# A change to a kernel

A Trainium2 kernel in Tile. Each change is traced through the code before it is run; then its result is given, and at the end why.

## The inputs

From the reference program:

~~~python
D_MODEL = 1024
BATCH = 1
SEQ = 512
DEPTH = 1
LN_EPS = 1e-5
RMS_EPS = 1e-6
GLA_HEADS = 4
GLA_DK = D_MODEL // 2
GLA_DV = D_MODEL
GLA_HK = GLA_DK // GLA_HEADS
GLA_HV = GLA_DV // GLA_HEADS
GLA_GATE_RANK = 16
GLA_TAU = 16.0
GLA_CHUNK = 64
MLA_HEADS = 8
MLA_Q_RANK = 384
MLA_KV_RANK = 256
MLA_NOPE = 128
MLA_ROPE = 64
MLA_V = 128
MLA_QK = MLA_NOPE + MLA_ROPE
ROPE_THETA = 10000.0
Q_BLOCK = 128
D_FF = 4 * D_MODEL
N_BRANCH = 2
DEEPNORM_ALPHA = (2.0 * DEPTH) ** 0.25
DEEPNORM_BETA = (8.0 * DEPTH) ** -0.25
IN_SPLITS = (GLA_DK, GLA_DK, GLA_DV, GLA_DV, GLA_GATE_RANK, MLA_Q_RANK, MLA_KV_RANK + MLA_ROPE, N_BRANCH * D_MODEL)
D_IN = sum(IN_SPLITS)
kernel_name = 'hybrid_gla_mla_deepnorm_block'
~~~

The reference program's inputs, by name, type and shape:

~~~text
x: float32 [1, 512, 1024]
positions: int32 [1, 512]
ln_in_g: float32 [1024]
ln_in_b: float32 [1024]
w_in: float32 [1, 1024, 5840]
w_gla_a2: float32 [1, 16, 512]
b_gla_a2: float32 [1, 512]
gla_norm_g: float32 [1, 1024]
w_o_gla: float32 [1, 1024, 1024]
q_a_norm_g: float32 [1, 384]
w_q_b: float32 [1, 384, 1536]
kv_a_norm_g: float32 [1, 256]
w_kv_b: float32 [1, 256, 2048]
w_o_mla: float32 [1, 1024, 1024]
b_gate: float32 [1, 2048]
w_out: float32 [1, 1024, 1024]
ln1_g: float32 [1, 1024]
ln1_b: float32 [1, 1024]
w_ff1: float32 [1, 1024, 4096]
w_ff2: float32 [1, 4096, 1024]
ln2_g: float32 [1, 1024]
ln2_b: float32 [1, 1024]
~~~

## The kernel

This version passes the check below.

~~~python
import math
from contextlib import ExitStack
import numpy as np
import concourse.bass as bass
import concourse.tile as tile
from concourse import mybir
from concourse._compat import with_exitstack
F32 = mybir.dt.float32
F32R = mybir.dt.float32r
BF = mybir.dt.bfloat16
I32 = mybir.dt.int32
U8 = mybir.dt.uint8
AF = mybir.ActivationFunctionType
ALU = mybir.AluOpType
AX = mybir.AxisListType
P = 128
T = 512
D = 1024
NT = T // P
NK = D // P
LN_EPS = 1e-5
RMS_EPS = 1e-6
GH = 4
HV = 256
MH = 8
QR = 384
KVR = 256
NOPE = 128
ROPE = 64
HQ = NOPE + ROPE
DFF = 4 * D
ALPHA = 2.0 ** 0.25
C_Q, C_K, C_V, C_R, C_A, C_G = 0, 512, 1024, 2048, 3072, 3792
LAT = 720
LQ = 16
LKV = 400
LKR = 656
MAGIC = 12582912.0
TWO_PI_1 = 6.28125
TWO_PI_2 = 0.0019350051879882812
TWO_PI_3 = 2.0 * math.pi - TWO_PI_1 - TWO_PI_2
PI_F = float(np.nextafter(np.float32(math.pi), np.float32(0.0)))
LEVELS = (1, 2, 4, 8, 16, 32, 64)
PACK_A = P + 2 * NK
PACK_B = 3 + 2 + NK + GH + 2 * NK + 2 * NK + P + 32
@with_exitstack
def tile_hybrid_block(ctx: ExitStack, tc: tile.TileContext, I, out, dbg=None):
    nc = tc.nc
    dbg = dbg or {}
    consts = ctx.enter_context(tc.tile_pool(name="consts", bufs=1))
    pa = ctx.enter_context(tc.tile_pool(name="pa", bufs=32))
    pb = ctx.enter_context(tc.tile_pool(name="pb", bufs=22))
    sm = ctx.enter_context(tc.tile_pool(name="sm", bufs=4))
    pm = ctx.enter_context(tc.tile_pool(name="pm", bufs=4, space=bass.MemoryType.PSUM))
    px = ctx.enter_context(tc.tile_pool(name="px", bufs=4, space=bass.MemoryType.PSUM))
    uid = [0]
    def nm(s):
        uid[0] += 1
        return f"{s}_{uid[0]}"
    TAG_C = ('h0', 'qn', 'PT1', 'res', 'bc', 'T1', 'T2')
    TAG_W = {'wraw': 3, 'whi': 2, 'wlo': 2}
    def A(shape, dt=F32, n="a"):
        tag, bufs = ("C", 8) if n in TAG_C else (n, TAG_W[n]) if n in TAG_W else ("A", 24)
        return pa.tile(shape, dt, tag=tag, bufs=bufs, name=nm(n))
    def B(shape, dt=F32, n="b"):
        return pb.tile(shape, dt, tag="B", name=nm(n))
    def S(shape, dt=F32, n="s"):
        return sm.tile(shape, dt, tag=n, name=nm(n))
    def MM(n="mm"):
        return pm.tile([P, T], F32, tag="mm", name=nm(n))
    def PX(shape=(P, T), dt=F32, n="px"):
        return px.tile(list(shape), dt, tag="px", name=nm(n))
    def f(ap):
        return ap.bitcast(F32)
    act = nc.scalar.activation
    vtt = nc.vector.tensor_tensor
    vts = nc.vector.tensor_scalar
    stt = nc.vector.scalar_tensor_tensor
    gtt = nc.gpsimd.tensor_tensor
    mm = nc.tensor.matmul
    def bcast_row(name):
        t = A([P, D], F32, "bc")
        src = I[name]
        nc.scalar.dma_start(t, bass.AP(tensor=src.tensor, offset=src.offset, ap=[[0, P], [1, D]]))
        return t
    def split(src, hi, lo, scale=None):
        if scale is None:
            act(hi, src, AF.Copy)
            return vtt(lo, src, f(hi), op=ALU.subtract)
        else:
            act(hi, src, AF.Copy, scale=scale)
            return stt(lo, src, scale, f(hi), op0=ALU.mult, op1=ALU.subtract)
    ca = consts.tile([P, PACK_A], F32, name="ca")
    nc.scalar.dma_start(ca, I["c_pack_a"])
    xt = []
    def load_x(*tts):
        for tt in tts:
            t = A([P, D], F32, "x")
            for c in (slice(0, T), slice(T, D)) if tt < 2 else (slice(0, D),):
                nc.sync.dma_start(t[:, c], I["x"][tt * P:(tt + 1) * P, c])
            xt.append(t)
    load_x(0, 1)
    ident = ca[:, 0:P]
    g_in = ca[:, P:P + NK]
    b_in = ca[:, P + NK:P + 2 * NK]
    mhalf = consts.tile([P, 8], F32, name="mhalf")
    nc.vector.memset(mhalf, -0.5)
    identr = consts.tile([P, P], F32R, name="identr")
    cmask = consts.tile([P, T], F32, name="cmask")
    stream = []
    st = {"dma": 0, "spl": 0, "gates": ()}
    DMA_AHEAD, SPLIT_AHEAD = 2, 1
    def plan(name, c0, n, k_lo=0, k_hi=None, heads=None, res=False, per=2):
        w = I[name]
        K = w.shape[0] // P
        k_hi = K if k_hi is None else k_hi
        idx = []
        for k0 in range(k_lo, k_hi, per):
            nk = min(per, k_hi - k0)
            if heads is None:
                src = w.rearrange("(k p) n -> p k n", p=P)
                dmas = [(slice(0, nk), src[:, k0:k0 + nk, c0:c0 + n], None)]
            else:
                hw, h0, nh = heads
                src = w.rearrange("(k p) (h c) -> p k h c", p=P, c=hw)
                cw = n // nh
                dmas = [(kk, src[:, k0 + kk, h0:h0 + nh, c0:c0 + cw], cw) for kk in range(nk)]
            idx.append(len(stream))
            stream.append({"dmas": dmas, "nk": nk, "n": n, "res": res})
        return {"idx": idx, "nk": k_hi - k_lo, "per": per}
    def pump(i):
        while st["dma"] < min(len(stream), i + 1 + DMA_AHEAD):
            e = stream[st["dma"]]
            st["dma"] += 1
            if "src" in e:
                continue
            raw = A([P, e["nk"], T * 2 // e["nk"]], F32, "wraw")
            for sl, src, cw in e["dmas"]:
                dst = raw[:, sl, :e["n"]]
                if cw is not None:
                    dst = dst.rearrange("p (h c) -> p h c", c=cw)
                nc.sync.dma_start(dst, src)
            e["raw"] = raw
        while st["spl"] < min(len(stream), i + 2 + SPLIT_AHEAD):
            e = stream[st["spl"]]
            if st["spl"] > i + e.get("ahead", SPLIT_AHEAD) and not e["res"]:
                break
            nk, n = e["nk"], e["n"]
            hi, lo = [A([P, nk, T * 2 // nk], F32R, w) for w in HOME["a" if e["res"] else e.get("home", "w")]]
            raw = e["src"]() if "src" in e else e.pop("raw")
            with ExitStack() as gates:
                for g in st["gates"]:
                    gates.enter_context(tc.issue_after(g.ins))
                st["ins"] = act(hi[:, :nk, :n], raw[:, :nk, :n], AF.Copy)
                vtt(lo[:, :nk, :n], raw[:, :nk, :n], f(hi[:, :nk, :n]), op=ALU.subtract)
            st["gates"] = ()
            e["w"] = (hi, lo)
            st["spl"] += 1
    def weights(pl, k):
        per = pl["per"]
        i = pl["idx"][k // per]
        pump(i)
        hi, lo = stream[i]["w"]
        return hi[:, k % per, :], lo[:, k % per, :]
    active = []
    def spawn(g):
        active.append(g)
        return g
    def step(g):
        try:
            next(g)
        except StopIteration:
            active.remove(g)
    WID = [2]
    def tick(width):
        for g in list(active[:width or WID[0]]):
            step(g)
    def finish(*gs):
        while any(g in active for g in gs):
            for g in list(active):
                if g in gs:
                    step(g)
    def part(x, i, c):
        return x[i][:, c] if isinstance(x, tuple) else x[:, i, c]
    def gemm_fm(pl, xs, n, evac, width=None, toks=slice(0, T), accs=None, guard=None):
        na = n // P
        accs = accs or [MM() for _ in range(na)]
        for k in range(pl["nk"]):
            hi, lo = weights(pl, k)
            xh, xl = part(xs[k], 0, toks), part(xs[k], 1, toks)
            first, last = k == 0, k == pl["nk"] - 1
            for a in range(na):
                c = slice(a * P, (a + 1) * P)
                o = accs[a][:, toks]
                mm(o, hi[:, c], xh, start=first, stop=False)
                mm(o, hi[:, c], xl, start=False, stop=False)
                mm(o, lo[:, c], xh, start=False, stop=last)
            if not last:
                tick(width)
        if guard:
            guard()
        if evac is not None:
            for a in range(na):
                evac(a, accs[a])
                if a == na // 2 - 1:
                    pump(pl["idx"][-1] + 1)
        tick(width)
        return accs
    def gemm_tm(pls, xs, n, evac, width=None, tts=range(NT), guard=None, ks=None, accs=None, new=None, fine=False):
        accs = {} if accs is None else accs
        share = n <= 256 and len(pls) == 1 and len(tts) == NT
        nk = pls[0]["nk"]
        for k in ks or range(nk):
            ws = [weights(pl, k) for pl in pls]
            first, last = k == 0, k == nk - 1
            for tt in tts:
                c = slice(tt * P, (tt + 1) * P)
                xh, xl = xs[k][:, 0, c], xs[k][:, 1, c]
                for j, (hi, lo) in enumerate(ws):
                    if first:
                        if share and tt % 2:
                            accs[tt, j] = accs[tt - 1, j][:, 256:]
                        else:
                            accs[tt, j] = (new or MM)()
                    o = accs[tt, j][:, :n]
                    opens = first and not (share and tt % 2)
                    mm(o, xh, hi[:, :n], start=opens, stop=False, skip_group_check=share)
                    mm(o, xh, lo[:, :n], start=False, stop=False, skip_group_check=share)
                    mm(o, xl, hi[:, :n], start=False, stop=last, skip_group_check=share)
                if fine:
                    tick(width)
            if not last and not fine:
                tick(width)
        if evac is None:
            return accs
        if guard:
            guard()
        todo = [(tt, j) for tt in tts for j in range(len(pls))]
        for i, (tt, j) in enumerate(todo):
            evac(tt, j, accs[tt, j])
            if i == len(todo) // 2 - 1:
                pump(pls[-1]["idx"][-1] + 1)
        tick(width)
    half = LAT // 2
    PL = {}
    for i in range(2):
        PL["lat", i] = plan("w_in", C_A + i * half, half, res=True)
    PL["q"] = plan("w_in", C_Q, T)
    PL["k"] = plan("w_in", C_K, T)
    for hp in range(2):
        PL["v", hp] = plan("w_in", C_V + hp * T, T)
        PL["r", hp] = plan("w_in", C_R + hp * T, T)
    def plan_qr(g):
        PL["qr", g] = plan("w_q_b", NOPE, 4 * ROPE, heads=(HQ, 4 * g, 4), per=4)
    for br in range(2):
        for mb in range(2):
            PL["g", br, mb] = plan("w_in", C_G + br * D + mb * T, T)
        plan_qr(br)
    def plan_pair(pr):
        PL["qn", pr] = plan("w_q_b", 0, 2 * P, heads=(HQ, 2 * pr, 2))
        PL["kn", pr] = plan("w_kv_b", 0, 2 * P, heads=(2 * P, 2 * pr, 2))
        PL["mv", pr] = plan("w_kv_b", P, 2 * P, heads=(2 * P, 2 * pr, 2))
    PL["yg", 0] = plan("w_o_gla", 0, T)
    plan_pair(0)
    PL["yg", 1] = plan("w_o_gla", T, T)
    plan_pair(1)
    plan_pair(2)
    plan_pair(3)
    for mb in range(2):
        PL["ym", mb] = plan("w_o_mla", mb * T, T)
    def plan_zip(key, specs):
        pls = [{"idx": [], "nk": 8, "per": 2} for _ in specs]
        for k0 in range(0, 8, 2):
            for j, (name, c0, kb, res) in enumerate(specs):
                pls[j]["idx"] += plan(name, c0, T, kb + k0, kb + k0 + 2, res=res)["idx"]
        PL[key] = pls
    plan_zip("out", [("w_out", 0, 0, True), ("w_out", T, 0, True)])
    FC = 4
    F1 = [((0, 4), (4, 2), (6, 2))] + [tuple((b, 2) for b in range(0, 8, 2))] * 3
    HOMES = "wwrawarawawawa"
    HOME = {"w": ("whi", "wlo"), "r": ("wraw", "wraw"), "a": ("xh", "xl")}
    WIN = (("11", 0, 0), ("21", 0, 1), ("11", 1, 0), ("21", 1, 1), ("T1", 0, 2), ("T1", 1, 2), ("T2", 0, 3), ("T2", 1, 3),
           ("T4", 0, 4), ("T4", 1, 4), ("22", 0, 5), ("22", 1, 5), ("T3", 0, 6), ("T3", 1, 6))
    def win_items(ci):
        return WIN if ci < FC - 1 else WIN[:8] + WIN[10:12] + WIN[8:10] + WIN[12:]
    fb = 0
    for ci in range(FC):
        nb = 8
        for b, w in F1[ci]:
            PL["f1", ci, b] = plan("w_ff1", (fb + b) * P, w * P, res=(ci == 0 and b == 0), per=8 // w)
        PL["f2", ci] = []
        for n, (op, hf, _) in enumerate(win_items(ci)):
            PL["f2", ci].append(len(stream))
            stream.append({"src": lambda q=(ci, op, hf): WQ[q], "nk": 2, "n": T, "res": False,
                           "ahead": 2, "home": "r" if ci == FC - 1 and n == 12 else HOMES[n]})
        fb += nb
    def ln_rows(src, dst, mv, on_act=False):
        bst = S([P, 2, 6], F32, "bst")
        for j in range(2):
            with ExitStack() as after:
                if j and "nmr" in st:
                    after.enter_context(tc.issue_after(st.pop("nmr").ins))
                nc.vector.bn_stats(bst[:, j, :], src[:, j * T:(j + 1) * T])
        nc.vector.bn_aggr(mv, bst)
        vts(mv[:, 1:2], mv[:, 1:2], LN_EPS, None, op0=ALU.add)
        st["pow"] = gtt(mv[:, 1:2], mv[:, 1:2], mhalf[:, 0:1], op=ALU.pow)
        if on_act:
            nmr = S([P, 1], F32, "nmr")
            st["nmr"] = stt(nmr, mv[:, 0:1], -1.0, mv[:, 1:2], op0=ALU.mult, op1=ALU.mult)
            act(dst, src, AF.Identity, scale=mv[:, 1:2], bias=nmr)
        else:
            vts(dst, src, mv[:, 0:1], mv[:, 1:2], op0=ALU.subtract, op1=ALU.mult)
    def ln_transpose(rows, g, b, outs, hf, alt=False, n="h0"):
        tk = slice(hf * 256, (hf + 1) * 256)
        for k in range(NK):
            if len(outs) <= k:
                outs.append(A([P, 2, T], F32R, n) if n == "h0" else (B([P, T], F32R, n), B([P, T], F32R, n)))
            p = MM() if alt and k in (4, 5) else PX()
            for i in range(2):
                nc.tensor.transpose(p[:, i * P:(i + 1) * P], rows[2 * hf + i][:, k * P:(k + 1) * P], ident)
            tmp = B([P, 256], F32, "lnt")
            hi, lo = part(outs[k], 0, tk), part(outs[k], 1, tk)
            ha = act(hi, p[:, :256], AF.Identity, scale=g[:, k:k + 1], bias=b[:, k:k + 1])
            if k % 2 and (alt or n == "h1"):
                act(tmp, p[:, :256], AF.Identity, scale=g[:, k:k + 1], bias=b[:, k:k + 1])
            else:
                vts(tmp, p[:, :256], g[:, k:k + 1], b[:, k:k + 1], op0=ALU.mult, op1=ALU.add)
            hd = (gtt if alt and k % 2 else vtt)(lo, tmp, f(hi), op=ALU.subtract)
            if n == "h1":
                st["ln"] = (ha, hd)
            yield hd
    mvin = consts.tile([P, NT, 2], F32, name="mvin")
    hT = []
    def ln_in0():
        for tt in range(2):
            ln_rows(xt[tt], xt[tt], mvin[:, tt, :], on_act=tt == 0)
        yield from ln_transpose(xt, g_in, b_in, hT, 0, alt=True)
    pump(-1)
    last_in = list(ln_in0())[4]
    act(identr, ident, AF.Copy)
    cb = consts.tile([P, PACK_B], F32, name="cb")
    nc.scalar.dma_start(cb, I["c_pack_b"])
    cut = np.cumsum([0, 3, 2, NK, GH, 2 * NK, NK, NK, P, 32]).tolist()
    qag, kvg, glg, bga, bgt, ln1g, ln1b, neg, invf = [cb[:, cut[i]:cut[i + 1]] for i in range(9)]
    posi = consts.tile([P, NT], I32, name="posi")
    nc.scalar.dma_start(posi, I["positions"].rearrange("(t p) -> p t", p=P))
    nl = len(LEVELS)
    lmask = cmask.bitcast(U8)[:, :nl * 256].rearrange("p (l o u i) -> p l o u i", l=nl, o=2, u=2)
    lmi = A([P, 2, len(LEVELS), 64], I32, "lmi")
    nc.scalar.dma_start(lmi[:, 0], I["c_lmask"])
    wa2 = B([80, T], F32, "wa2")
    nc.gpsimd.memset(wa2, 0.0)
    for i in range(3):
        nc.scalar.dma_start(wa2[32 * i:32 * i + 16, :], I["w_gla_a2"])
    hbg = consts.tile([P, 2 * NK], F32, name="hbg")
    cs2 = consts.tile([P, NT, ROPE], F32, name="cs2")
    sn2 = consts.tile([P, NT, ROPE], F32, name="sn2")
    def prep():
        with tc.issue_after(st["pow"].ins):
            nc.gpsimd.memset(lmi[:, 1], 0)
        for li, s in enumerate(LEVELS):
            nc.gpsimd.dma_start(lmi[s:, 1, li], I["c_lmask"][:P - s, li])
        with tc.issue_after(last_in.ins):
            vts(hbg, bgt, 0.5, None, op0=ALU.mult)
        posf = consts.tile([P, NT], F32, name="posf")
        with tc.issue_after(last_in.ins):
            nc.vector.tensor_copy(posf, posi)
        ang = B([P, NT, 32], F32, "ang")
        for tt in range(NT):
            vts(ang[:, tt, :], invf, posf[:, tt:tt + 1], None, op0=ALU.mult)
        yield
        angs = []
        for sh in (0.0, 0.25):
            kq = B([P, NT, 32], F32, "kq")
            vts(kq, ang, 1.0 / (2.0 * math.pi), sh, op0=ALU.mult, op1=ALU.add)
            vts(kq, kq, MAGIC, None, op0=ALU.add)
            vts(kq, kq, MAGIC, None, op0=ALU.subtract)
            r = B([P, NT, 32], F32, "rr")
            stt(r, kq, -TWO_PI_1, ang, op0=ALU.mult, op1=ALU.add)
            stt(r, kq, -TWO_PI_2, r, op0=ALU.mult, op1=ALU.add)
            stt(r, kq, -TWO_PI_3, r, op0=ALU.mult, op1=ALU.add)
            vts(r, r, sh * 2.0 * math.pi, PI_F, op0=ALU.add, op1=ALU.min)
            vts(r, r, -PI_F, None, op0=ALU.max)
            angs.append(r)
            yield
        act(sn2[:, :, 32:], angs[0], AF.Sin)
        act(cs2[:, :, :32], angs[1], AF.Sin)
        nc.vector.tensor_copy(cs2[:, :, 32:], cs2[:, :, :32])
        vts(sn2[:, :, :32], sn2[:, :, 32:], -1.0, None, op0=ALU.mult)
        yield
    def rope(src, cs, sn, dst, tmp, tmp2):
        vtt(tmp, src, cs, op=ALU.mult)
        vtt(tmp2[..., 0:32], src[..., 32:64], sn[..., 0:32], op=ALU.mult)
        vtt(tmp2[..., 32:64], src[..., 0:32], sn[..., 32:64], op=ALU.mult)
        gtt(dst, tmp, tmp2, op=ALU.add)
    lat = [None] * NT
    def ev_lat(i):
        def e(a, j, ps):
            if lat[a] is None:
                lat[a] = A([P, LAT], F32, "lat")
            if (a + i) % 2 == 0:
                nc.vector.tensor_copy(lat[a][:, i * half:(i + 1) * half], ps[:, :half])
            else:
                act(lat[a][:, i * half:(i + 1) * half], ps[:, :half], AF.Copy)
        return e
    QK = [None] * GH
    def ev_q(a, ps):
        QK[a] = A([P, 2, T], F32, "qk")
        act(QK[a][:, 1, :], ps, AF.Copy, scale=P ** -0.5)
    def ev_k(a, ps):
        nc.vector.tensor_copy(QK[a][:, 0, :], ps)
    qlT, ckT, GL, KKs = [], [], [], []
    aT = B([80, T], F32R, "aT")
    wa = B([80, T], F32R, "wa")
    def rms_T(c0, n, g, outs):
        ss = S([P, NT], F32, "ss")
        for tt in range(NT):
            j = B([P, T], F32, "sqj")
            with tc.issue_after(st["ins"].ins):
                act(j[:, :n], lat[tt][:, c0:c0 + n], AF.Square, accum_out=ss[:, tt:tt + 1])
        vts(ss, ss, 1.0 / n, RMS_EPS, op0=ALU.mult, op1=ALU.add)
        rs = S([P, NT], F32, "rs")
        gtt(rs, ss, mhalf[:, :NT], op=ALU.pow)
        yield
        for tt in range(NT):
            vts(lat[tt][:, c0:c0 + n], lat[tt][:, c0:c0 + n], rs[:, tt:tt + 1], None, op0=ALU.mult)
        yield
        for k in range(n // P):
            p = PX()
            for tt in range(NT):
                nc.tensor.transpose(p[:, tt * P:(tt + 1) * P], lat[tt][:, c0 + k * P:c0 + (k + 1) * P], ident)
            yield
            o = A([P, 2, T], F32R, "latT")
            split(p, o[:, 0, :], o[:, 1, :], scale=g[:, k:k + 1])
            outs.append(o)
    t_ln = [None]
    def latents():
        p = PX()
        for tt in range(NT):
            nc.tensor.transpose(p[:16, tt * P:(tt + 1) * P], lat[tt][:, 0:16], ident)
        act(wa, wa2, AF.Copy)
        vtt(wa[64:80], wa2[64:80], f(wa[64:80]), op=ALU.subtract)
        act(aT, wa2, AF.Copy, scale=0.0)
        yield
        for i in (0, 2):
            act(aT[32 * i:32 * i + 16], p[:16, :], AF.Copy)
        at = B([16, T], F32, "at")
        vtt(at, p[:16, :], f(aT[0:16]), op=ALU.subtract)
        nc.vector.tensor_copy(aT[32:48], at)
        yield
        azs = []
        for h in range(GH):
            z = PX()
            mm(z, wa[:, h * P:(h + 1) * P], aT, start=True, stop=True)
            az = B([P, T], F32, "az")
            last = act(az, z, AF.Abs, bias=bga[:, h:h + 1])
            g = B([P, T], F32, "g")
            vts(g, z, bga[:, h:h + 1], 0.0, op0=ALU.add, op1=ALU.min)
            azs.append(az)
            GL.append(g)
            if h % 2 == 1:
                yield
        with tc.issue_after(last.ins):
            for h in range(GH):
                last = act(azs[h], azs[h], AF.Exp, scale=-1.0)
        yield
        with tc.issue_after(last.ins):
            for h in range(GH):
                last = act(azs[h], azs[h], AF.Ln, bias=1.0)
        t_ln[0] = last
        for h in range(GH):
            gtt(GL[h], GL[h], azs[h], op=ALU.subtract)
        yield
    def latents2():
        yield from rms_T(LQ, QR, qag, qlT)
        yield from rms_T(LKV, KVR, kvg, ckT)
        kr = B([P, NT, ROPE], F32, "kr")
        kt1 = B([P, NT, ROPE], F32, "kt1")
        kt2 = B([P, NT, ROPE], F32, "kt2")
        for tt in range(NT):
            rope(lat[tt][:, LKR:LKR + ROPE], cs2[:, tt, :], sn2[:, tt, :], kr[:, tt, :], kt1[:, tt, :], kt2[:, tt, :])
        yield
        krh = B([P, NT, 2, ROPE], F32R, "krh")
        krl = B([P, NT, 2, ROPE], F32R, "krl")
        nc.gpsimd.memset(f(krl[:, :, 1, :]), 0.0)
        for i in range(2):
            act(krh[:, :, i, :], kr, AF.Copy)
        vtt(krl[:, :, 0, :], kr, f(krh[:, :, 0, :]), op=ALU.subtract)
        yield
        KK = A([P, 2, T], F32R, "KK")
        p = PX(dt=F32R)
        for tt in range(NT):
            nc.tensor.transpose(p[:, tt * P:(tt + 1) * P], krh[:, tt].rearrange("p a b -> p (a b)"), identr)
        act(KK[:, 0, :], f(p), AF.Copy)
        p = PX(dt=F32R)
        for tt in range(NT):
            nc.tensor.transpose(p[:, tt * P:(tt + 1) * P], krl[:, tt].rearrange("p a b -> p (a b)"), identr)
        yield
        act(KK[:, 1, :], f(p), AF.Copy)
        KKs.append(KK)
    def lr(t2, s):
        v = t2[:, 0, :]
        return bass.AP(tensor=v.tensor, offset=v.offset, ap=[v.ap[0], [2 * s, T // (2 * s)], [T + s, 2], [1, s]])
    def pairs(v, s):
        return v.rearrange("p (n two s) -> p n two s", two=2, s=s)
    Vh = [None] * GH
    Rg = [None] * GH
    ogT = [None] * NK
    def proj_v(hp, guard=None):
        hs = (2 * hp, 2 * hp + 1)
        def e(a, j, ps):
            for i, h in enumerate(hs):
                if Vh[h] is None:
                    Vh[h] = (A([P, NT, HV], F32R, "vh"), A([P, NT, HV], F32R, "vl"))
                split(ps[:, i * HV:(i + 1) * HV], Vh[h][0][:, a, :], Vh[h][1][:, a, :])
        gemm_tm([PL["v", hp]], hT, T, e, guard=guard)
    def proj_r(hp):
        hs = (2 * hp, 2 * hp + 1)
        def e(a, j, ps):
            th = B([P, T], F32, "th")
            act(th, ps, AF.Tanh, scale=0.5)
            for i, h in enumerate(hs):
                if Rg[h] is None:
                    Rg[h] = A([P, NT, HV], F32, "rg")
                stt(Rg[h][:, a, :], th[:, i * HV:(i + 1) * HV], 1.0, ps[:, i * HV:(i + 1) * HV],
                    op0=ALU.add, op1=ALU.mult)
        gemm_tm([PL["r", hp]], hT, T, e)
    SS = [None] * GH
    def gla_levels(h):
        qk = QK[h]
        QK[h] = None
        rp = A([P, 2, T], F32, "rp")
        nc.vector.tensor_copy(rp[:, 1, :], GL[h])
        nc.gpsimd.memset(rp[:, 0, :], 0.0)
        SD = B([P, NT, P], F32, "SD")
        s128 = kq = None
        def advance(s):
            v = rp[:, 0, :]
            def view(off, side, step):
                return bass.AP(tensor=v.tensor, offset=v.offset + off, ap=[v.ap[0], [side, 2], [2 * s, T // (2 * s)], [step, s]])
            new = view(0, T + s, 1)
            vtt(new, new, view(T + 2 * s - 1, -s, 0), op=ALU.add)
        def half_lr(t2, s, i):
            v = t2[:, 0, :]
            return bass.AP(tensor=v.tensor, offset=v.offset + 2 * i * P,
                           ap=[v.ap[0], [2 * s, P // s], [T + s, 2], [1, s]])
        def packed(M, s, i):
            v = M[:, i, 0, :]
            return bass.AP(tensor=v.tensor, offset=v.offset,
                           ap=[v.ap[0], [2 * s, P // s], [s + (-2 * P if i else 2 * P), 2], [1, s]])
        def taken(v, s, step):
            return bass.AP(tensor=v.tensor, offset=v.offset + s, ap=[v.ap[0], [step, 2], [2 * s, P // s], [1, s]])
        def vec(s):
            E = B([P, T], F32, "E")
            act(pairs(E, s), lr(rp, s), AF.Exp, scale=1.0 / 16.0)
            if s > 64:
                M = B([P, T], F32, "M")
                vtt(pairs(M, s), pairs(E, s), lr(qk, s), op=ALU.mult)
            else:
                M = B([P, 2, 2, P], F32, "M")
                for i in range(2):
                    vtt(packed(M, s, i), pairs(E[:, 2 * i * P:2 * (i + 1) * P], s), half_lr(qk, s, i), op=ALU.mult)
            if s < 256:
                advance(s)
            return M
        def take(s, p):
            nonlocal s128, kq
            if s <= 64:
                mk = lmask[:, LEVELS.index(s)].rearrange("p o u (n s) -> p o (u n) s", s=s)
                nc.vector.copy_predicated(taken(SD[:, 0, :], s, 2 * P - s), mk, taken(p[:, :2 * P], s, -s))
            elif s == 128:
                s128 = B([P, 2, 2, P], F32R, "s128")
                split(p[:, :256].rearrange("p (a b) -> p a b", b=P), s128[:, 0], s128[:, 1])
            else:
                split(p[:, :256], kq[:, 0, 0], kq[:, 0, 1])
        q1 = B([P, NT, 64], F32, "q1")
        act(q1, pairs(rp[:, 1, :], 1)[:, :, 1, :], AF.Exp, scale=1.0 / 16.0)
        xs = [B([P, 2, 192], F32, "x1") for _ in range(2)]
        for i in range(2):
            side = qk[:, 1 - i, 2 * i * P:2 * (i + 1) * P]
            act(xs[i][:, :, :P], side.rearrange("p (t i) -> p t i", i=P), AF.Copy)
            vtt(xs[i][:, :, P:], q1[:, 2 * i:2 * i + 2, :],
                side.rearrange("p (t n two) -> p t n two", t=2, two=2)[:, :, :, 1 - i], op=ALU.mult)
        advance(1)
        yield
        px1 = []
        for i in range(2):
            p = PX()
            for t in range(2):
                c = slice((2 * i + t) * P, (2 * i + t + 1) * P)
                mm(p[:, t * 192:(t + 1) * 192], qk[:, i, c], xs[i][:, t, :], start=True, stop=True)
            px1.append(p)
        s = 2
        M = vec(2)
        yield
        for i, p in enumerate(px1):
            pt = p[:, :384].rearrange("p (t c) -> p t c", c=192)
            d = SD[:, 2 * i:2 * i + 2, :]
            vtt(d, pt[:, :, :P], ident[:, None, :].to_broadcast([P, 2, P]), op=ALU.mult)
            nc.vector.copy_predicated(d.rearrange("p t (n two) -> p t n two", two=2)[:, :, :, 1 - i],
                                      lmask[:, 0, i], pt[:, :, P:])
        prev = None
        while s < T:
            p = PX()
            if s <= 64:
                for u in range(2):
                    mm(p[:, u * P:(u + 1) * P], M[:, 0, u, :], M[:, 1, u, :], start=True, stop=True)
            elif s == 128:
                for i in range(2):
                    mm(p[:, i * P:(i + 1) * P], M[:, 2 * i * P:(2 * i + 1) * P],
                       M[:, (2 * i + 1) * P:(2 * i + 2) * P], start=True, stop=True)
            else:
                for j in range(2):
                    nc.tensor.transpose(p[:, j * P:(j + 1) * P], M[:, j * P:(j + 1) * P], ident)
                kq = A([P, 2, 2, 256], F32R, "kq")
                split(M[:, 256:], kq[:, 1, 0], kq[:, 1, 1])
            if prev is not None:
                take(*prev)
            prev = (s, p)
            s *= 2
            if s < T:
                M = vec(s)
            yield
        sd = A([P, 2, NT, P], F32R, "sd")
        p = PX()
        for u in range(2):
            nc.tensor.transpose(p[:, u * P:(u + 1) * P], SD[:, 2 + u, :], ident)
        act(sd[:, 0, :2], SD[:, :2], AF.Copy)
        gtt(sd[:, 1, :2], SD[:, :2], f(sd[:, 0, :2]), op=ALU.subtract)
        take(*prev)
        yield
        pt = p[:, :2 * P].rearrange("p (u i) -> p u i", i=P)
        split(pt, sd[:, 0, 2:], sd[:, 1, 2:])
        SS[h] = (sd, s128, kq)
        yield
    def gla_out(h):
        while SS[h] is None or Vh[h] is None or Rg[h] is None:
            yield
        sd, s128, kq = SS[h]
        vh, vl = Vh[h]
        p = PX()[:, :HV]
        for j in range(2):
            kh, kl = [kq[:, 0, w, j * P:(j + 1) * P] for w in range(2)]
            mm(p, kh, vh[:, j, :], start=j == 0, stop=False)
            mm(p, kh, vl[:, j, :], start=False, stop=False)
            mm(p, kl, vh[:, j, :], start=False, stop=j == 1)
        sh, sl = B([P, HV], F32R, "gst"), B([P, HV], F32R, "gst")
        split(p, sh, sl)
        ss = S([P, NT], F32, "gss")
        ps = []
        for i in range(NT):
            if i % 2 == 0:
                ps.append(PX())
            o = ps[i // 2][:, (i % 2) * HV:(i % 2 + 1) * HV]
            todo = [(sd[:, 0, i, :], sd[:, 1, i, :], vh[:, i, :], vl[:, i, :])]
            if i % 2:
                todo.append((s128[:, 0, i // 2, :], s128[:, 1, i // 2, :], vh[:, i - 1, :], vl[:, i - 1, :]))
            if i > 1:
                c = slice((i - 2) * P, (i - 1) * P)
                todo.append((kq[:, 1, 0, c], kq[:, 1, 1, c], sh, sl))
            for n, (ah, al, bh, bl) in enumerate(todo):
                mm(o, ah, bh, start=n == 0, stop=False)
                mm(o, ah, bl, start=False, stop=False)
                mm(o, al, bh, start=False, stop=n == len(todo) - 1)
            sq = B([P, HV], F32, "osq")
            act(sq, o, AF.Square, accum_out=ss[:, i:i + 1])
            if i >= 1:
                yield
        vts(ss, ss, 4.0 / HV, 4.0 * RMS_EPS, op0=ALU.mult, op1=ALU.add)
        rs = S([P, NT], F32, "grs")
        gtt(rs, ss, mhalf[:, :NT], op=ALU.pow)
        yield
        og = [B([P, 2, HV], F32, "og") for _ in range(2)]
        for i in range(NT):
            o = ps[i // 2][:, (i % 2) * HV:(i % 2 + 1) * HV]
            stt(og[i // 2][:, i % 2, :], o, rs[:, i:i + 1], Rg[h][:, i, :], op0=ALU.mult, op1=ALU.mult)
        yield
        for kk in range(2):
            k = 2 * h + kk
            p = PX()
            for tt in range(NT):
                nc.tensor.transpose(p[:, tt * P:(tt + 1) * P], og[tt // 2][:, tt % 2, kk * P:(kk + 1) * P], ident)
            yield
            o = A([P, 2, T], F32R, "ogT")
            split(p, o[:, 0, :], o[:, 1, :], scale=glg[:, k:k + 1])
            ogT[k] = o
    omT = [None] * MH
    STAG = 3
    QS = [None] * MH
    scale = HQ ** -0.5
    def mla_qr(g):
        qst = []
        def ev_qr(a, j, ps):
            src = ps[:, :4 * ROPE].rearrange("p (h c) -> p h c", c=ROPE)
            csb = cs2[:, a, None, :].to_broadcast([P, 4, ROPE])
            snb = sn2[:, a, None, :].to_broadcast([P, 4, ROPE])
            t1 = B([P, 4, ROPE], F32, "rt1")
            t2 = B([P, 4, ROPE], F32, "rt2")
            rope(src, csb, snb, t1, t1, t2)
            q2 = B([P, 4, 2, ROPE], F32R, "q2")
            split(t1, q2[:, :, 0, :], q2[:, :, 1, :], scale=scale)
            qst.append(q2)
        gemm_tm([PL["qr", g]], qlT, 4 * ROPE, ev_qr)
        def tr():
            for h in range(4):
                p = PX(dt=F32R)
                for tt in range(NT):
                    nc.tensor.transpose(p[:, tt * P:(tt + 1) * P], qst[tt][:, h].rearrange("p a b -> p (a b)"), identr)
                yield
                q = B([P, T], F32R, "QS")
                act(q, f(p), AF.Copy)
                QS[4 * g + h] = q
        return spawn(tr())
    def mla_pair(pr):
        vt = [None] * NT
        qn = [None] * 2
        kn = [None] * 2
        def ev_v(a, j, ps):
            t = B([P, 2, 256], F32R, "mv")
            split(ps[:, :256], t[:, 0, :], t[:, 1, :])
            vt[a] = t
        def ev_n(dst, sc):
            def e(a, ps):
                dst[a] = A([P, 2, T], F32R, "qn")
                split(ps, dst[a][:, 0, :], dst[a][:, 1, :], scale=sc)
            return e
        gemm_fm(PL["qn", pr], qlT, 256, ev_n(qn, scale))
        gemm_fm(PL["kn", pr], ckT, 256, ev_n(kn, None))
        return ([spawn(mla_head(2 * pr + a, a, qn[a], kn[a], vt)) for a in range(2)],
                lambda guard=None: gemm_tm([PL["mv", pr]], ckT, 256, ev_v, guard=guard))
    def mla_head(h, hl, qn, kn, vt):
        for _ in range((0 if h == MH - 1 else STAG) * hl):
            yield
        KK, qs = KKs[0], QS[h]
        Ps = []
        P02 = B([P, T], F32, "P02")
        for i in range(NT):
            n = P * (i + 1)
            nn = max(n, 2 * P)
            c = slice(i * P, (i + 1) * P)
            p = PX()
            o = p[:, :nn]
            mm(o, qn[:, 0, c], kn[:, 0, :nn], start=True, stop=False)
            mm(o, qn[:, 0, c], kn[:, 1, :nn], start=False, stop=False)
            mm(o, qn[:, 1, c], kn[:, 0, :nn], start=False, stop=False)
            mm(o, qs[:, c], KK[:, 0, :nn], start=False, stop=False)
            mm(o, qs[:, c], KK[:, 1, :nn], start=False, stop=True)
            mx = S([P, 1], F32, "mx")
            Pm = P02[:, :P] if i == 0 else P02[:, P:] if i == 2 else B([P, T], F32, "Pm")
            nc.vector.tensor_tensor_reduce(Pm[:, :n], p[:, :n], cmask[:, T - n:], -1.0, 3.0e38,
                                           op0=ALU.add, op1=ALU.min, accum_out=mx)
            sme = S([P, 1], F32, "sme")
            act(Pm[:, :n], Pm[:, :n], AF.Exp, scale=-1.0, bias=mx, accum_out=sme)
            nc.vector.reciprocal(sme, sme)
            vts(Pm[:, :n], Pm[:, :n], sme, None, op0=ALU.mult)
            Ps.append(Pm)
            if i != 0:
                yield
        PT = [A([P, 2, T], F32R, "PT0"), A([P, 2, T], F32R, "PT1"), B([P, 2, 256], F32R, "PT2")]
        plan_t = ([(i, 0, i) for i in range(4)], [(i - 1, 1, i) for i in range(1, 4)] + [(3, 3, 3)],
                  [(i - 2, 2, i) for i in range(2, 4)])
        for b, (pl, pt) in enumerate(zip(plan_t, PT)):
            n = len(pl) * P
            p = PX()
            for cc, j, i in pl:
                nc.tensor.transpose(p[:, cc * P:(cc + 1) * P], Ps[i][:, j * P:(j + 1) * P], ident)
            split(p[:, :n], pt[:, 0, :], pt[:, 1, :])
            if b != 1:
                yield
        PT0, PT1, PT2 = PT
        while vt[NT - 1] is None:
            yield
        o = PX()
        for j in range(NT):
            c = slice(hl * P, (hl + 1) * P)
            vh, vl = vt[j][:, 0, c], vt[j][:, 1, c]
            if j == 0:
                ph, pl, od = PT0[:, 0, :], PT0[:, 1, :], o
            elif j == 1:
                ph, pl, od = PT1[:, 0, :384], PT1[:, 1, :384], o[:, 128:]
            elif j == 2:
                ph, pl, od = PT2[:, 0, :], PT2[:, 1, :], o[:, 256:]
            else:
                ph, pl, od = PT1[:, 0, 384:], PT1[:, 1, 384:], o[:, 384:]
            mm(od, vh, ph, start=j == 0, stop=False)
            mm(od, vh, pl, start=False, stop=False)
            mm(od, vl, ph, start=False, stop=j == NT - 1)
        yield
        om = A([P, 2, T], F32R, "omT")
        st["om"] = split(o, om[:, 0, :], om[:, 1, :])
        omT[h] = om
    def ln_in1():
        for i in range(4):
            if i == 0:
                load_x(2)
            if i == 2:
                load_x(3)
            yield
        with tc.issue_after(last_in.ins):
            for tt in (2, 3):
                ln_rows(xt[tt], xt[tt], mvin[:, tt, :])
        yield
        yield from ln_transpose(xt, g_in, b_in, hT, 1, alt=False)
    t_ln1 = spawn(ln_in1())
    t_prep = None
    for hf in range(2):
        if hf == 1:
            finish(t_ln1)
            t_prep = spawn(prep())
        for i in range(2):
            gemm_tm([PL["lat", i]], hT, half, ev_lat(i), tts=(2 * hf, 2 * hf + 1))
    t_lat = spawn(latents())
    gemm_fm(PL["q"], hT, T, ev_q)
    t_lat2 = spawn(latents2())
    gemm_fm(PL["k"], hT, T, ev_k)
    finish(t_prep, t_lat)
    lv = [False] * GH
    def lane_levels():
        for o in range(2):
            with tc.issue_after(last_in.ins):
                nc.vector.tensor_copy(lmask[:, :, o], lmi[:, o, :, None, :].to_broadcast([P, len(LEVELS), 2, 64]))
        for h in range(GH):
            yield from gla_levels(h)
            lv[h] = True
    def lane_out():
        for h in range(GH):
            yield from gla_out(h)
    t_lv, t_out = spawn(lane_levels()), spawn(lane_out())
    def levels_upto(h):
        while not lv[h]:
            step(t_lv)
    WID[0] = 3
    proj_v(0)
    proj_r(0)
    finish(t_lat2)
    proj_v(1)
    proj_r(1)
    t_gla = [t_lv, t_out]
    gt = [None] * NK
    for br in range(2):
        for mb in range(2):
            def ev_g(a, ps):
                m = mb * 4 + a
                if gt[m] is None:
                    gt[m] = A([P, 2, T], F32, "gt")
                act(gt[m][:, br, :], ps, AF.Tanh, scale=0.5, bias=hbg[:, br * NK + m:br * NK + m + 1])
            gemm_fm(PL["g", br, mb], hT, T, ev_g)
        mla_qr(br)
    hT = None
    def y_gla(mb):
        def ev_y(a, ps):
            g = gt[mb * 4 + a]
            stt(g[:, 0, :], g[:, 0, :], 1.0, ps, op0=ALU.add, op1=ALU.mult)
        gemm_fm(PL["yg", mb], ogT, T, ev_y)
    mT = []
    def y_mla(mb, guard=None):
        def ev_y2(a, ps):
            g = gt[mb * 4 + a]
            stt(g[:, 1, :], g[:, 1, :], 1.0, ps, op0=ALU.add, op1=ALU.mult)
            vtt(g[:, 0, :], g[:, 0, :], g[:, 1, :], op=ALU.add)
            m = A([P, 2, T], F32R, "mT")
            st["om"] = split(g[:, 0, :], m[:, 0, :], m[:, 1, :], scale=0.5)
            mT.append(m)
        gemm_fm(PL["ym", mb], omT_lazy, T, ev_y2, guard=guard)
    class Lazy:
        def __getitem__(self, h):
            while omT[h] is None:
                tick(2)
            return omT[h]
    omT_lazy = Lazy()
    finish(*t_gla)
    nc.gpsimd.memset(cmask[:, :T - P], 0.0)
    nc.gpsimd.tensor_copy(cmask[:, T - P:], neg)
    WID[0] = 2
    y_gla(0)
    WID[0] = 4
    t0, mv = mla_pair(0)
    mv()
    y_gla(1)
    t1, mv = mla_pair(1)
    mv(lambda: finish(*t0))
    t2, mv = mla_pair(2)
    mv(lambda: finish(*t1))
    t3, mv = mla_pair(3)
    mv(lambda: finish(*t2))
    y_mla(0)
    res = []
    def residual():
        for tt in range(NT):
            t = A([P, D], F32, "res")
            nc.sync.dma_start(t, I["x"][tt * P:(tt + 1) * P, :])
            res.append(t)
            yield
        bg, bb = bcast_row("ln_in_g"), bcast_row("ln_in_b")
        yield
        act(bg, bg, AF.Copy, scale=ALPHA)
        act(bb, bb, AF.Copy, scale=ALPHA)
        yield
        while len(mT) < NK:
            yield
        for tt in range(NT):
            t = res[tt]
            with tc.issue_after(st["om"].ins):
                stt(t, t, mvin[:, tt, 0:1], bg, op0=ALU.subtract, op1=ALU.mult)
                stt(t, t, mvin[:, tt, 1:2], bb, op0=ALU.mult, op1=ALU.add)
            yield
    def ev_res(a, j, ps):
        vtt(res[a][:, j * T:(j + 1) * T], ps, res[a][:, j * T:(j + 1) * T], op=ALU.add)
    acc01 = {}
    t_res = spawn(residual())
    def out_early():
        gemm_tm(PL["out"], mT, T, None, tts=(0, 1), ks=range(4), accs=acc01, new=PX)
    y_mla(1, out_early)
    h1T = []
    def ln1(hf):
        for tt in (2 * hf, 2 * hf + 1):
            mv = S([P, 2], F32, "mv")
            ln_rows(res[tt], res[tt], mv)
        yield
        for k, _ in enumerate(ln_transpose(res, ln1g, ln1b, h1T, hf, n="h1")):
            if k % 2:
                yield
    gemm_tm(PL["out"], mT, T, ev_res, tts=(0, 1), ks=range(4, NK), accs=acc01)
    finish(t_res)
    t_ln = spawn(ln1(0))
    gemm_tm(PL["out"], mT, T, ev_res, tts=(2, 3), fine=True)
    finish(t_ln)
    st["gates"] = st["ln"]
    t_ln = spawn(ln1(1))
    accs = gemm_fm(PL["f1", 0, 0], h1T, T, None, toks=slice(0, 256))
    finish(t_ln)
    def residual1():
        bg, bb = bcast_row("ln1_g"), bcast_row("ln1_b")
        yield
        with tc.issue_after(st["ln"][1].ins):
            vts(bg, bg, ALPHA, None, op0=ALU.mult)
            vts(bb, bb, ALPHA, None, op0=ALU.mult)
            vtt(res[0], res[0], bg, op=ALU.mult)
        yield
        for tt in range(NT):
            if tt:
                vtt(res[tt], res[tt], bg, op=ALU.mult)
            vtt(res[tt], res[tt], bb, op=ALU.add)
            yield
    LN2 = [None] * NT
    def ln2_stats(tt, j, w=T, c0=0):
        if LN2[tt] is None:
            LN2[tt] = (B([P, 4 if tt == 3 else 2, 6], F32, "bst"), S([P, 2], F32, "mv"))
        c = j * T + c0
        i = 2 * j + c0 // w if tt == 3 else j
        nc.vector.bn_stats(LN2[tt][0][:, i, :], res[tt][:, c:c + w])
    def ln2(tt):
        r = res[tt]
        rows = out[tt * P:(tt + 1) * P, :]
        bst, mv = LN2[tt]
        mean, rstd = mv[:, 0:1], mv[:, 1:2]
        nc.vector.bn_aggr(mv, bst)
        if tt < 3:
            act(rstd, rstd, AF.Copy, bias=LN_EPS)
            gtt(rstd, rstd, mhalf[:, 0:1], op=ALU.pow)
            stt(r, r, mean, gb[0], op0=ALU.subtract, op1=ALU.mult)
            act(r, r, AF.Copy, scale=rstd)
            nc.gpsimd.dma_start(rows, r, accum_op=ALU.add)
            return
        vts(rstd, rstd, LN_EPS, None, op0=ALU.add)
        gtt(rstd, rstd, mhalf[:, 0:1], op=ALU.pow)
        for j in range(2):
            c = slice(j * T, (j + 1) * T)
            stt(r[:, c], r[:, c], mean, gb[0][:, c], op0=ALU.subtract, op1=ALU.mult)
        for j in range(2):
            c = slice(j * T, (j + 1) * T)
            stt(r[:, c], r[:, c], rstd, gb[1][:, c], op0=ALU.mult, op1=ALU.add)
            nc.sync.dma_start(rows[:, c], r[:, c])
    def win_load(ci):
        w2 = I["w_ff2"].rearrange("(k p) n -> p k n", p=P)
        for op, i, j in (("12", 0, 1), ("11", 0, 0), ("22", 1, 1), ("21", 1, 0)):
            for hf in range(2):
                t = A([P, 2, T], F32, "wq")
                k0 = 8 * ci + 4 * hf + i
                nc.gpsimd.dma_start(t, w2[:, k0:k0 + 3:2, j * T:(j + 1) * T])
                WQ[ci, op, hf] = t
    def win_sums(ci):
        def held(*a, **kw):
            with ExitStack() as gates:
                if "ev" in st:
                    gates.enter_context(tc.issue_after(st["ev"].ins))
                vtt(*a, **kw)
        for hf in range(2):
            q12 = WQ.pop((ci, "12", hf))
            t1 = WQ[ci, "T1", hf] = A([P, 2, T], F32, "T1")
            held(t1, q12, WQ[ci, "11", hf], op=ALU.subtract)
            yield
            held(q12, WQ[ci, "22", hf], q12, op=ALU.subtract)
            WQ[ci, "T3", hf] = q12
            yield
            t2 = WQ[ci, "T2", hf] = A([P, 2, T], F32, "T2")
            held(t2, q12, WQ[ci, "11", hf], op=ALU.add)
            yield
    def win_hid(R, ops):
        a11, a12, a21, a22 = R[:, 0, :256], R[:, 1, :256], R[:, 0, 256:], R[:, 1, 256:]
        X = A([P, 4, 256], F32, "hx")
        vtt(X[:, 0], a21, a22, op=ALU.add)
        vtt(X[:, 1], X[:, 0], a11, op=ALU.subtract)
        yield
        vtt(X[:, 2], a12, X[:, 1], op=ALU.subtract)
        vtt(X[:, 3], a11, a21, op=ALU.subtract)
        yield
        xh, xl = A([P, 4, 256], F32R, "xh"), A([P, 4, 256], F32R, "xl")
        split(X, xh, xl)
        yield
        t = B([P, 2, 256], F32R, "a22")
        split(a22, t[:, 0], t[:, 1])
        ops[2], ops[3], ops[5], ops[6] = [(xh[:, i], xl[:, i]) for i in range(4)]
        ops[4] = (t[:, 0], t[:, 1])
        yield
    def win_f2(ci, hid):
        bank = {}
        end = ci == FC - 1
        items = win_items(ci)
        def product(n, pp, t, cols=slice(0, T), new=None):
            op, hf, ph = items[n]
            hi, lo = stream[PL["f2", ci][n]]["w"]
            key = ({3: 0, 6: 0, 5: 2}.get(ph, ph), t)
            opens = key not in bank
            if opens:
                bank[key] = (PX if key[0] < 2 else MM)()
            o, c = bank[key], slice(t * P, (t + 1) * P)
            if new is not None:
                o, opens = new, hf == 0 and pp == 0
            while ph not in hid[2 * hf + pp]:
                tick(4)
            xh, xl = hid[2 * hf + pp][ph]
            mm(o, xh[:, c], hi[:, pp, cols], start=opens, stop=False, skip_group_check=True)
            mm(o, xh[:, c], lo[:, pp, cols], start=False, stop=False, skip_group_check=True)
            mm(o, xl[:, c], hi[:, pp, cols], start=False, stop=hf == 1 and pp == 1, skip_group_check=True)
            return o
        for n, (op, hf, ph) in enumerate(items[:8] if end else items):
            pump(PL["f2", ci][n])
            for pp in range(2):
                for t in range(2):
                    product(n, pp, t)
                tick(4)
            if n in (5, 6):
                t2, q21 = WT.pop((ci, n - 5))
                vtt(t2, t2, q21, op=ALU.subtract)
                WQ[ci, "T4", n - 5] = t2
            if end and n == 6:
                gb.extend([bcast_row("ln2_g"), bcast_row("ln2_b")])
                for tt in range(3):
                    nc.sync.dma_start(out[tt * P:(tt + 1) * P, :], gb[1])
            if hf == 1:
                for t in range(2):
                    o = bank[{3: 0, 6: 0, 5: 2}.get(ph, ph), t]
                    if end and ph == 3:
                        st["p6"] = vtt(res[t][:, T:], res[t][:, T:], o, op=ALU.add)
                        continue
                    e = B([P, T], F32, "ev")
                    st["ev"] = act(e, o, AF.Copy, scale=-1.0 if ph == 4 else 1.0)
                    for tt, j in (((0, 0),), ((0, 0),), ((2, 1),), ((0, 1),), ((2, 0),), ((0, 1),), ((2, 0), (2, 1)))[ph]:
                        nc.gpsimd.dma_start(res[tt + t][:, j * T:(j + 1) * T], e, accum_op=ALU.add)
            if n == 9 and not end:
                win_load(ci + 1)
        if not end:
            return
        pump(PL["f2", ci][13])
        def tile_product(ns, t, c0=0, w=T, new=None):
            for n in ns:
                for pp in range(2):
                    o = product(n, pp, t, slice(c0, c0 + w), new)
                    tick(4)
            return o
        for t in range(2):
            with tc.issue_after(st["p6"].ins):
                ln2_stats(t, 0)
        for t in range(2):
            o = tile_product((8, 9), t)
            vtt(res[t][:, T:], res[t][:, T:], o, op=ALU.add)
            ln2_stats(t, 1)
            ln2(t)
        for t in range(2):
            r = res[2 + t]
            o = tile_product((12, 13), t)
            r2 = r.rearrange("p (j c) -> p j c", c=T)
            vtt(r2, r2, o[:, None, :].to_broadcast([P, 2, T]), op=ALU.add)
            if t == 0:
                ln2_stats(2, 1)
                o = tile_product((10, 11), t)
                vtt(r[:, :T], r[:, :T], o, op=ALU.subtract)
                ln2_stats(2, 0)
                ln2(2)
                continue
            for j in range(2):
                ln2_stats(3, 1, 256, j * 256)
            for j in range(2):
                c = slice(j * 256, (j + 1) * 256)
                o = tile_product((10, 11), t, j * 256, 256, PX()[:, :256])
                vtt(r[:, c], r[:, c], o, op=ALU.subtract)
                ln2_stats(3, 0, 256, j * 256)
        ln2(3)
    gb = []
    WQ, WT = {}, {}
    for ci in range(FC):
        nb = 8
        hid = []
        if ci == 0:
            win_load(0)
        def ev_h(a, ps):
            r = B([P, T], F32, "relu")
            act(r, ps, AF.Relu)
            if a % 2 == 0:
                hid.append({"R": A([P, 2, T], F32, "hr")})
            ops = hid[-1]
            R = ops["R"]
            act(R[:, a % 2, :], r, AF.Square)
            if a % 2:
                h1 = A([P, 2, 2, 256], F32R, "h1p")
                split(R[:, :, :256], h1[:, 0], h1[:, 1])
                ops[0], ops[1] = [(h1[:, 0, i], h1[:, 1, i]) for i in range(2)]
                spawn(win_hid(R, ops))
        for b, w in F1[ci]:
            if ci == 0 and b == 0:
                gemm_fm(PL["f1", ci, b], h1T, T, ev_h, toks=slice(256, T), accs=accs)
                t_r1 = spawn(residual1())
            else:
                gemm_fm(PL["f1", ci, b], h1T, w * P, ev_h, width=2)
            if b == 0:
                t_ws = spawn(win_sums(ci))
        if ci == 0:
            finish(t_r1)
        finish(t_ws)
        for hf in range(2):
            WT[ci, hf] = (WQ[ci, "T2", hf], WQ[ci, "21", hf])
        win_f2(ci, hid)
_FLAT = {
    'x': (T, D), 'positions': (T,), 'ln_in_g': (D,), 'ln_in_b': (D,), 'w_in': (D, 5840), 'w_gla_a2': (16, 512),
    'w_o_gla': (D, D), 'w_q_b': (QR, MH * HQ), 'w_kv_b': (KVR, MH * 256), 'w_o_mla': (D, D), 'w_out': (D, D),
    'ln1_g': (D,), 'ln1_b': (D,), 'w_ff1': (D, DFF), 'w_ff2': (DFF, D), 'ln2_g': (D,), 'ln2_b': (D,),
}
def _host(inputs):
    arrays = {n: np.ascontiguousarray(np.asarray(inputs[n]).reshape(s)) for n, s in _FLAT.items()}
    def cols(name):
        return np.asarray(inputs[name]).reshape(-1, P).T
    e = np.arange(0, ROPE, 2, dtype=np.float32) / np.float32(ROPE)
    invf = (np.float32(1.0) / np.power(np.float32(10000.0), e)).astype(np.float32)
    i = np.arange(P)
    neg = np.where(i[:, None] >= i[None, :], 0.0, -1e30).astype(np.float32)
    lm = np.zeros((P, len(LEVELS), 64), np.int32)
    for li, s in enumerate(LEVELS):
        right = i.reshape(-1, 2, s)[:, 1, :].reshape(-1)
        lm[:, li] = (i[:, None] // (2 * s) == right[None, :] // (2 * s)) & ((i[:, None] // s) % 2 == 0)
    arrays['c_lmask'] = lm
    arrays['c_pack_a'] = np.ascontiguousarray(np.concatenate(
        [np.eye(P, dtype=np.float32), cols('ln_in_g'), cols('ln_in_b')], axis=1))
    arrays['c_pack_b'] = np.ascontiguousarray(np.concatenate(
        [cols(n) for n in ('q_a_norm_g', 'kv_a_norm_g', 'gla_norm_g', 'b_gla_a2', 'b_gate', 'ln1_g', 'ln1_b')]
        + [neg, np.broadcast_to(invf, (P, 32))], axis=1))
    return arrays
def kernel(**inputs):
    import concourse.bacc as _bacc
    import concourse.tile as _tile
    from concourse.bass_utils import run_bass_kernel_spmd as _run
    nc = _bacc.Bacc("TRN2", target_bir_lowering=False, num_devices=1)
    arrays, aps = {}, {}
    for name, a in _host(inputs).items():
        arrays[f"in_{name}_dram"] = a
        aps[name] = nc.dram_tensor(f"in_{name}_dram", a.shape, mybir.dt.from_np(a.dtype), kind="ExternalInput").ap()
    o = nc.dram_tensor("out_0_dram", (T, D), F32, kind="ExternalOutput").ap()
    with _tile.TileContext(nc, schedule_with_timeline_sim=True) as tc:
        tile_hybrid_block(tc, aps, o)
    r = _run(nc, [arrays], core_ids=[0])
    return r.results[0]["out_0_dram"].reshape(1, T, D)
~~~

## The check

Each version is built for the chip and then run in the instruction-level simulator with its race detector on. The run must end, and the outputs must be finite and agree with the reference within bounds. A version can fail by a data race, a semaphore race, a deadlock, NaN or inf, wrong values, a read of memory that it has not written, or a refusal by the build. The simulator fills memory that was never written with NaN and refuses most reads of bytes that still belong to an earlier tile. Tile gives a tile its slot at its first write; tiles of one tag take their slots in the order in which the code first writes them, while other ready work may be reordered; a deadlock over slots is found when the kernel is built.

## Change 1, to the kernel above

~~~diff
--- before.py
+++ after.py
@@ -172,8 +172,10 @@
         except StopIteration:
             active.remove(g)
     WID = [2]
-    def tick(width):
+    def tick(width, end=False):
         for g in list(active[:width or WID[0]]):
+            if end and g is st.get("calm") and not st.get("open"):
+                continue
             step(g)
     def finish(*gs):
         while any(g in active for g in gs):
@@ -204,7 +206,7 @@
                 evac(a, accs[a])
                 if a == na // 2 - 1:
                     pump(pl["idx"][-1] + 1)
-        tick(width)
+        tick(width, True)
         return accs
     def gemm_tm(pls, xs, n, evac, width=None, tts=range(NT), guard=None, ks=None, accs=None, new=None, fine=False):
         accs = {} if accs is None else accs
@@ -240,7 +242,7 @@
             evac(tt, j, accs[tt, j])
             if i == len(todo) // 2 - 1:
                 pump(pls[-1]["idx"][-1] + 1)
-        tick(width)
+        tick(width, True)
     half = LAT // 2
     PL = {}
     for i in range(2):
@@ -583,6 +585,7 @@
                 side.rearrange("p (t n two) -> p t n two", t=2, two=2)[:, :, :, 1 - i], op=ALU.mult)
         advance(1)
         yield
+        st["open"] = True
         px1 = []
         for i in range(2):
             p = PX()
@@ -599,6 +602,7 @@
             vtt(d, pt[:, :, :P], ident[:, None, :].to_broadcast([P, 2, P]), op=ALU.mult)
             nc.vector.copy_predicated(d.rearrange("p t (n two) -> p t n two", two=2)[:, :, :, 1 - i],
                                       lmask[:, 0, i], pt[:, :, P:])
+        st["open"] = False
         prev = None
         while s < T:
             p = PX()
@@ -833,6 +837,7 @@
     proj_v(0)
     proj_r(0)
     finish(t_lat2)
+    st["calm"] = t_lv
     proj_v(1)
     proj_r(1)
     t_gla = [t_lv, t_out]
~~~

### Trace

1. The hunks, in order.
 - `tick(width, end=False)`: when `end` is true, a generator equal to `st.get("calm")` is skipped unless `st["open"]` is truthy.
 - The final tick of `gemm_fm` becomes `tick(width, True)`.
 - The final tick of `gemm_tm` becomes `tick(width, True)`.
 - `gla_levels` sets `st["open"] = True` after its first yield, before the `px1` tiles are made.
 - `gla_levels` sets `st["open"] = False` after the copies out of `px1`.
 - `st["calm"] = t_lv` is set after `finish(t_lat2)`, before `proj_v(1)`.
 No tile shape, tag, operand or semaphore line changes. Only trace order moves: `t_lv` takes fewer steps at gemm ends.

2. Are the names legal? `st` is a dict made before `pump`; its keys are "dma", "spl", "gates", "ins", "pow", "nmr", "ln", "om", "ev", "p6". "calm" and "open" collide with none. `gla_levels` is a closure in the same function and mutates a dict item, so no `nonlocal` is needed. Before "calm" is set, `st.get("calm")` is None and no generator is None. This closes.

3. Does the skip change which others run? `list(active[:width or WID[0]])` is cut before the skip, so a skipped lane still holds its place and no later lane is promoted. After `finish(t_lat2)` the active list is `[t_lv, t_out]`, then with tr generators appended, width 3. `t_out` still steps at each end tick.

4. When is "open" true? The order is: yield after `advance(1)`; on resumption `open = True`, `px1` matmuls, `M = vec(2)`, yield; on resumption the copies from `px1`, `open = False`, then the loop's first trip. So "open" is seen true by a tick only while the lane is suspended at the yield after `vec(2)`, when two PX tiles are held. There the end tick steps it as before. At all other points in the loop `prev` holds one PX tile across a yield, and the end tick now skips the lane.

5. PSUM slots: `px` has bufs=4, one tag. Could holding `prev` longer put four live PX tiles ahead of a fifth whose release depends on later work? `t_out` in `gla_out` makes `ps` of two PX tiles held over several yields, plus the first `p` for the state, released by its split in the same step. After the norm it makes one more `p` held over a yield. Per-lane peaks: lv one held plus one new (two momentarily), or two held at `px1` plus the new `p` at s=2, where the copies precede it; out two held, plus a transposed `p`, whose `og` reads already ended the use of `ps`. In any interleaving lv holds at most 2 and out at most 2.

6. Worst trip: lv suspended with `px1` (2 held), out creates `ps[0]`, `ps[1]` (2 held): four live. Then lv resumes: its reads of `px1` come before its `PX()`, so the slots free. If out resumes, its `stt` on `ps` precedes the transposes. With the lane holding `prev`, lv's next trip allocates `p` and then `take(*prev)`: 2 for lv and 2 for out, four. At s=256's end: `p = PX()` for the SD transposes with `prev` held, then `take(*prev)`; again 2.

7. The `tr` generator of `mla_qr` holds one PX between yields. Can lv 2, out 2 and tr 1 exceed four? Take lv holding `prev`, out holding `ps` (2), tr holding `p` (1): four; lv then writes a new `p` before `take(*prev)`: a fifth. The slot goes to any freed one. The fifth needs a release: out's `ps` is read by `stt` traced later, tr's by `act` traced later, and lv's `prev` by `take` after the fifth's matmul in program order. PE instructions for `p` wait for a slot; the reading `take` does not depend on `p`, only on its matmul and SD, so it may be scheduled while `p`'s first write waits. Tile reorders ready work, and here the slot constraint on tag `px` binds the first write of `p`, not `take`. So `take` (DVE, or ACT and DVE in `split`) frees the slot. Likewise `tr`'s `act` depends only on its own transposes.

8. Does any reader of a held PX need a later PX? `stt` into `og` needs `rs` from all four `sq`, which need `ps[1]`, first written after `ps[0]`. With `ps[0]` held, the tiles between must release: lv's `prev` readers need SD and nothing later in PX; `px1` likewise; tr likewise. At s=128, `split` writes `s128`; no PX needed. So each chain drains, whatever the interleaving.

9. Could delaying lv move it past a consumer? `gla_out` yields while `SS[h] is None`; `finish(*t_gla)` steps both to the end before `y_gla(0)`, and `finish` does not go through `tick`. `levels_upto` is not called. `Lazy` uses `tick(2)` with `end` False, and by then lv is gone. No spin.

10. SBUF slots: tag B has 22, tag A 24. The levels lane now ends later, so `QK[h]`, GL (B) and `hT` live longer. 11. Counting lv steps: `gla_levels` has 12 yields per head (2, 8 in the loop, 2 after). Head 3 spans lv steps 37 to 48: `kq` at step 46, `sd` at step 47. Before the change, `proj_v(0)`, `proj_r(0)`, `proj_v(1)`, `proj_r(1)` and g(0,0) give 8 ticks each, 40, and g(0,1) gives 7 before its evacuation, so lv is at 47: `sd` comes just before `gt[4]`.
 With the change, skips fall at 23 (head 1, local 11), 30 (head 2, local 6) and 37 (head 3, local 1); "open" is false at each. At the g(0,1) evacuation lv is at 44, local 8. So `gt[4..7]` now precede `kq` and `sd` of head 3 in tag A.

12. Out lane, by tick number: head 1 runs from tick 25 and completes `ogT[3]` at 32; `SS[2]` appears at lv step 36, tick 38; `ogT[4]` is written at 44 and `ogT[5]` at 45, before the evacuation after tick 47.

13. Tag A tiles first written before head 3's `sd` and not yet releasable: `latT` 5 (three for `w_q_b`, two for `w_kv_b`, used until `mla_pair(3)`), `KK` 1, `gt` 8, `ogT` 6, `vh` and `vl` of head 3 2, `rg` of head 3 1, `kq` 1. That is 24, the whole of `("A", 24)`. `rp` and `qk` of head 3 are free after `vec(256)`, and `hT` is in tag C.
 `sd` is the 25th. Head 3's `vh`, `vl`, `rg` and `kq` are released by `gla_out(3)`, which reads `sd`. `gt` and `ogT` are released by `y_gla`, which needs `ogT[6]` and `ogT[7]`, written after `sd`. `latT` and `KK` need `mla_pair`, whose A tiles come later still. Nothing can free a slot.
 Before the change the 25th was `gt[7]`, and head 3's output could release `kq` and `sd` without it.

14. Operands and values are unchanged, and no PSUM chain closes a cycle. The slot cycle in tag A follows from first-write order, so reordering cannot avoid it. The forecast is a deadlock over slots found at the build.

Verdict before the run: it deadlocks (chance of passing: 4 in 100).

### Result

The version deadlocked.

~~~text
DeadlockException: Deadlock detected!
Tile sd_516_2585 (needed by I-2589, InstActivation from kernel.py::632) is waiting for a slot of tag 'A' of pool 'pa' (bufs=24); all of that tag's slots are held by KK_198_1075, gt_432_2214, gt_433_2216, gt_437_2224, gt_438_2226, gt_482_2458, gt_483_2460, gt_487_2468, gt_488_2470, kq_495_2509, latT_150_831, latT_155_857, latT_157_877, latT_175_957, latT_182_992, ogT_316_1644, ogT_323_1678, ogT_379_1955, ogT_390_1999, ogT_464_2356, ogT_472_2394, rg_383_1979, vh_326_1697, vl_327_1698.
Tile mm_590_3020 (needed by I-3028, InstMatmult from kernel.py::197) is waiting for a slot of tag 'mm' of pool 'pm' (bufs=4); all of that tag's slots are held by mm_571_2936, mm_572_2943, mm_588_3018, mm_589_3019.
Tile whi_596_3060 (needed by I-3062, InstActivation from kernel.py::154) is waiting for a slot of tag 'whi' of pool 'pa' (bufs=2); all of that tag's slots are held by whi_569_2930, whi_580_2994.
Tile wraw_606_3135 (needed by I-3136, InstDMACopy from kernel.py::142) is waiting for a slot of tag 'wraw' of pool 'pa' (bufs=3); all of that tag's slots are held by wraw_579_2992, wraw_595_3058, wraw_602_3102.
If the tiles on a line above must be live at the same time, raise bufs= for their tag or give some of them another tag.
  line 1173, in kernel: with _tile.TileContext(nc, schedule_with_timeline_sim=True) as tc:
~~~

## Trying a fix

Step 13 is confirmed: `sd_516` is the 25th tile of tag 'A' (bufs=24), with all eight `gt` tiles among the holders. A repair must write head 3's `kq` and `sd` before `gt[4..7]`; `levels_upto` as a guard supplies that and keeps the skips.

~~~diff
--- before.py
+++ after.py
@@ -850,5 +850,5 @@
                     gt[m] = A([P, 2, T], F32, "gt")
                 act(gt[m][:, br, :], ps, AF.Tanh, scale=0.5, bias=hbg[:, br * NK + m:br * NK + m + 1])
-            gemm_fm(PL["g", br, mb], hT, T, ev_g)
+            gemm_fm(PL["g", br, mb], hT, T, ev_g, guard=(lambda: levels_upto(GH - 1)) if mb else None)
         mla_qr(br)
     hT = None
~~~

The guard runs the levels lane from step 44 to its end, so `sd` is the 23rd tile at most. Once `rp` and `qk` are free, 21 remain and `gt[7]` is the 25th, as before the change; `gla_out(3)` frees `kq` and `sd` for it. The output lane holds no PX tile there. The risk is the burst of level steps in tags B and px; each drains through its own readers, so the risk is small. Chance of passing: 88 in 100.

The patched version passed the check.

The run confirms that the deadlock is gone and no other fault shows; the patched version was not run on a chip. The patch cures the fault. The cause's "A repair must write head 3's `kq` and `sd` before `gt[4..7]`" asks too much: before `gt[7]` is enough. The three skips stay, but the lane's remaining steps bunch before the evacuation, without output-lane steps between. Stepping only until `sd` is written would do by the count.

## Why change 1 failed

The deciding rule, stated with the check, is that tiles of one tag are first written in code order, so reordering cannot help. Before the change the levels lane was at step 47 at the g(0,1) evacuation, which put `sd` ahead of `gt[4]`. The tile over the limit was then `gt[7]`, and `gla_out(3)` could free slots without it. The waits on `mm`, `whi` and `wraw` are likely consequences.

On a chip. The build stops while the instructions are being ordered, so no program exists and nothing reaches a chip.

The trace in hindsight. The trace's forecast was right and reached the real cause; steps 11 to 13 decided it, and their counts hold on a recount.

Step 10 is false in "`hT` live longer": `gla_levels` never reads `hT`, whose readers are the gemms and whose order is unchanged. Nothing rested on it.

Steps 5 to 8 weighed the PX ring; the message reports no wait on tag `px`, and the patched version passed. Step 13 is false in saying that `y_gla` releases `gt`: `y_gla` only updates `g[:, 0, :]`, and the last reader is `ev_y2` in `y_mla`. Because `y_mla` needs what `y_gla` writes, the cycle stands.

Step 9's remark that `levels_upto` is not called held for the changed version; the patched version calls it as the guard.

To carry over. When a change delays one generator lane against others sharing a slot tag, recount the lane's position at each burst of first writes and check that some holder can be freed without the tile over the limit.
